# A change to a kernel

A Trainium2 kernel in raw Bass. Each change is traced through the code before it is run; then its result is given, and at the end why.

## The inputs

From the reference program:

~~~python
D_MODEL = 1024
BATCH = 1
SEQ = 512
DEPTH = 1
D_MIX = D_MODEL
DA_HEADS = 4
DA_HEAD_DIM = 64
DA_VAL_DIM = 2 * DA_HEAD_DIM
DA_QK = DA_HEADS * 2 * DA_HEAD_DIM
DA_WIDTH = DA_HEADS * DA_VAL_DIM
ML_HEADS = 4
ML_HEAD_DIM = (D_MIX - DA_WIDTH) // ML_HEADS
ML_WIDTH = ML_HEADS * ML_HEAD_DIM
ML_CONV = 4
ML_CHUNK = 64
IN_SPLITS = (DA_QK, DA_QK, DA_WIDTH, ML_WIDTH, ML_WIDTH, ML_WIDTH, ML_WIDTH, ML_HEADS, ML_HEADS)
N_IN = sum(IN_SPLITS)
MEM_LEN = 256
X_HEADS = 4
X_HEAD_DIM = D_MODEL // X_HEADS
N_GROUPS = 4
EXPERTS_PER_GROUP = 8
N_EXPERTS = N_GROUPS * EXPERTS_PER_GROUP
TOP_K = 2
D_EXPERT = 512
MOE_BLOCK = 128
Q_BLOCK = 128
ROPE_THETA = 10000.0
EPS = 1e-6
DEPTH_2 = 2
N_A = DEPTH_2 // 2
N_B = DEPTH_2 - N_A
CONV_CH = D_MODEL
CONV_W = 3
HEAD_DIM = 64
N_HEADS = D_MODEL // HEAD_DIM
N_KV_HEADS = 4
GROUP = N_HEADS // N_KV_HEADS
WINDOW = 128
BLOCK = 128
ROT_DIM = HEAD_DIM // 4
ROPE_THETA_2 = 500000.0
NEG_INF = -1e30
_drawn_inputs = setup_inputs
def setup_inputs(seed=0):
    out = dict(first_inputs(seed))
    for name, value in second_inputs(seed + 1).items():
        if name != "x":
            out[name + "_2"] = value
    return out
def setup_inputs(seed=0):
    import zlib
    import numpy as np
    out = dict(_drawn_inputs(seed))
    spreads = {}
    factors = {'ml_conv_b': 2.809,
     'ml_norm_g': 2.915,
     'norm_x_g': 4.585,
     'norm_mem_g': 5.724,
     'b_router_group': 3.744,
     'b_router_expert': 4.88,
     'ln_a_2': 2.677,
     'ln_kv_2': 8.0,
     'k_norm_2': 8.0,
     'ln_b_2': 8.0,
     'q_norm_2': 8.0,
     'sinks_2': 64.0}
    for name, (base, spread) in spreads.items():
        noise = np.random.default_rng([zlib.crc32(name.encode()), seed]).standard_normal(out[name].shape)
        drawn = base * np.exp(spread * noise) if base else spread * noise
        out[name] = jnp.asarray(drawn.astype(out[name].dtype))
    for name, factor in factors.items():
        out[name] = (out[name] * factor).astype(out[name].dtype)
    return out
~~~

## The kernel

This version passes the check below. Parts that the changes do not touch are left out, as marked.

~~~python
import math
from contextlib import ExitStack
import numpy as np
import concourse.bass as bass
from concourse import mybir
F32 = mybir.dt.float32
F32R = mybir.dt.float32r
BF16 = mybir.dt.bfloat16
I32 = mybir.dt.int32
U32 = mybir.dt.uint32
ALU = mybir.AluOpType
ACT = mybir.ActivationFunctionType
AX = mybir.AxisListType
P = 128
D = 1024
SEQ = 512
NT = SEQ // P
KD = D // P
MEM = 256
MT = MEM // P
HEADS = 4
DA_DIM = 64
# ... lines 23 to 27 left out
GROUPS = 4
EXPERTS = 32
PER_GROUP = EXPERTS // GROUPS
SLOTS = 64
TILES = SEQ // SLOTS
OVER = 2 * SEQ // SLOTS - 1
ITEMS = EXPERTS + OVER
NOWHERE = 4096.0
WH = 16
# ... lines 37 to 39 left out
CHUNK = 4096
HALF = CHUNK // 2
# ... lines 42 to 45 left out
CONST_AT = {}
# ... lines 47 to 51 left out
def shape_constants():
    c = np.zeros((P, CONST_N), np.float32)
    def put(name, a):
        at, n = CONST_AT[name]
# ... lines 56 to 87 left out
def first_plan():
    plan = [(("x_t", k), "dve") for k in range(KD)]
# ... lines 90 to 119 left out
    for i in range(16 + 2):
        if i < 16:
            plan.append((("xs", i), "act"))
        if i >= 2:
# ... lines 124 to 134 stand in the diff
    for half in range(2):
        for name, by in (("c", "act"), ("u", "dve"), ("z", "act"), ("b", "dve")):
            plan += [((name, j), by) for j in range(4 * half, 4 * half + 4)]
# ... lines 138 to 180 left out
        self.filled = filled
        self.after = after
        self.emptied = of_engine
def number(opened, closed, by, base, act0, dve0):
    assert sorted(map(str, opened)) == sorted(map(str, closed))
    count, emptied = {"act": act0, "dve": dve0}, {}
# ... lines 187 to 189 left out
    filled = {what: base + n + 1 for n, what in enumerate(closed)}
    uses = {}
    for n, what in enumerate(opened):
        last = opened[n - 8] if n >= 8 else None
        after = (by[last], emptied[last]) if last else None
# ... lines 195 to 202 left out
def build(nc, a, out):
# ... lines 204 to 206 left out
    U, act1, dve1 = number(order1, order1, dict(plan1), 0, 0, 0)
    V, _, _ = number(*second_plan(), n1, act1, dve1)
    ctx = ExitStack()
    with ctx:
# ... lines 211 to 213 left out
        def sem(name):
            if name not in sems:
                sems[name] = ctx.enter_context(nc.semaphore(name))
            return sems[name]
# ... lines 218 to 223 left out
        ring = [region(f"ring{i}", CHUNK) for i in range(5)]
        X = sb("X", NT * D)
        XN = region("XN", NT * D)
        HT = region("HT", KD * SEQ)
        A0 = region("A0", KD * SEQ)
        A1 = region("A1", KD * (SEQ + CONV1 - 1))
        B0 = sb("B0", NT * SEQ)
        B1 = sb("B1", NT * HEADS * (P + 1))
        B2 = sb("B2", NT * SEQ)
        E = region("E", NT * SEQ)
# ... lines 234 to 241 left out
        y_dram = nc.dram_tensor("y_dram", (4 * SEQ, 512), F32).ap()
        def const(name, rows=P):
            at, n = CONST_AT[name]
            return cst[0:rows, at:at + n]
        ident = const("ident")
        taken = [0]
        def col(n):
            at = taken[0]
# ... lines 250 to 252 left out
        g_mix, g_x, g_mem, g_ffn, g_a, g_kv, g_b = (col(KD) for _ in range(7))
# ... lines 254 to 258 left out
        router_b = col(GROUPS + EXPERTS)
        k_gain, q_gain, sink, sink_hr, sink_neg = col(WD), col(WD), col(WH), col(WH), col(WH)
        ss, ms, root, rstd = col(80), col(80), col(80), col(80)
# ... lines 262 to 266 left out
        def f3(t, shape, at=0):
            n = int(np.prod(shape))
            v = t[:, at:at + n]
            if len(shape) == 2:
                return v.rearrange("p (a b) -> p a b", a=shape[0])
            return v.rearrange("p (a b c) -> p a b c", a=shape[0], b=shape[1])
        x_rows, xn, hT = f3(X, (NT, D)), f3(XN, (NT, D)), f3(HT, (KD, SEQ))
# ... lines 274 to 283 left out
        yT = f3(XN, (KD, SEQ))
# ... lines 285 to 294 left out
        mem_rows = f3(A1, (MT, D))
        memT, mem_lo = f3(A0, (KD, MEM)), f3(A0, (KD, MEM), KD * MEM)
        lowT = f3(ring[4], (KD, SEQ))
# ... lines 298 to 305 stand in the diff
        xgT = [f3(B0, (4, 2, SLOTS), 512 * b) for b in range(2)]
        gT = [f3(B0, (4, SLOTS), 1024 + 256 * b) for b in range(2)]
        sil = [B1[:, 0:512], B1[:, 512:1024]]
        gg = [B1[:, 1024:1536], B1[:, 1536:2048]]
        tab_w = B2[:, 2 * ITEMS:3 * ITEMS]
        router_w = f3(B2, (KD, GROUPS + EXPERTS), 256)
        sel1h = f3(B2, (2, NT, EXPERTS), 600)
        selb = f3(B2, (NT, EXPERTS), 860)
        rw = B2[:, 1000:2048]
        tab_g, tab_s = ints[:, 0:ITEMS], ints[:, ITEMS:2 * ITEMS]
        idx_g = [ints[:, 2 * ITEMS + q:2 * ITEMS + q + 1] for q in range(4)]
# ... lines 317 to 319 left out
        dve_n, pool_n = [0], [0]
        act_step, dve_step, pool_step = sem("act_step"), sem("dve_step"), sem("pool_step")
        bank_filled = sem("bank_filled")
        emptied = {"act": sem("emptied_by_act"), "dve": sem("emptied_by_dve")}
        def wait_emptied(eng, use):
            eng.wait_ge(emptied[use.by], use.emptied)
        def then_own(eng, ins, step, n):
            n[0] += 1
            ins.then_inc(step, 1)
            eng.wait_ge(step, n[0])
        def w_cols(w, c0, n=512):
            return w.rearrange("(p k) n -> p k n", k=KD)[:, :, c0:c0 + n]
        def w_nat(w, c0, n=512):
            return w.rearrange("(k p) n -> p k n", p=P)[:, :, c0:c0 + n]
        lg = f3(rw, (NT, GROUPS + EXPERTS), 0)
        el = f3(rw, (NT, PER_GROUP), 224)
        dif, pexp = f3(rw, (NT, 8), 256), f3(rw, (NT, 8), 320)
        tmp_g, tmp_e = f3(rw, (NT, GROUPS), 288), f3(rw, (NT, PER_GROUP), 352)
        most_g, most_1, most_2, chosen_g = (rw[:, 160 + NT * n:160 + NT * (n + 1)] for n in range(4))
# ... lines 339 to 349 stand in the diff
        g_fin = B0[:, 0:D]
        cbuf, zbuf = f3(B2, (4, SEQ)), f3(B0, (4, SEQ))
        vbuf = f3(B1, (4, SEQ + CONV2 - 1))
# ... lines 353 to 367 left out
        def add_chunk(name, src, us, last, by_half=True):
            chunk_no[name] = len(chunk_list)
            chunk_list.append((src, us[last].filled, by_half))
# ... lines 371 to 377 left out
        for n in range(2):
            add_chunk(f"xk{n}", w_cols(a["w_xk"][0], 512 * n), U, ("xk", 4 * n + 3))
        for n in range(2):
            add_chunk(f"xv{n}", w_cols(a["w_xv"][0], 512 * n), U, ("xv", n, MT - 1))
# ... lines 382 to 388 stand in the diff
                add_chunk(f"{name}{n}", w_cols(w_a, D * f + 512 * n), V, (name, 4 * n + 3))
        for n in range(2):
            add_chunk(f"wa{n}", w_nat(a["w_out_a_2"][0], 512 * n), V, ("wa", n, 3), n == 0)
# ... lines 392 to 403 left out
        def quarter(g, high):
            at = HALF * (g % 2)
# ... lines 406 to 421 left out
        we_loaded = [[sem(f"we_loaded{b}{j}") for j in range(3)] for b in range(3)]
        def expert_weights(e):
            one = lambda w: w[0, bass.ds(e, 1)]
            return [one(a["w1"]).rearrange("o (h p k) n -> p (o h) (k n)", h=2, p=P),
                    one(a["w3"]).rearrange("o (h p k) n -> p (o h) (k n)", h=2, p=P),
                    one(a["w2"]).rearrange("o (p k) n -> p (o k n)", p=P)]
        def as_expert(t, j):
            return f3(t, (2, 2048)) if j < 2 else t[:, 0:CHUNK]
        def w_slot_as(b, j):
            return as_expert(w_slot[b][j], j)
        block = ctx.enter_context(nc.Block())
        @block.sync
        def _(sp):
# ... lines 435 to 442 left out
            for c in range(first_chunks):
# ... lines 444 to 447 left out
                if c == 0:
                    sp.dma_start(w_gates, w_cols(w_in, 3584, 8)).then_inc(sem("w_gates_loaded"), 16)
                if c == 1:
                    for dst, name, k in ((g_x, "norm_x_g", KD), (g_mem, "norm_mem_g", KD), (g_ffn, "norm_ffn_g", KD),
                                         (g_a, "ln_a_2", KD), (g_b, "ln_b_2", KD)):
                        sp.dma_start(dst, a[name][0].rearrange("(p k) -> p k", k=k)).then_inc(sem("more_loaded"), 16)
                    sp.dma_start(g_kv, a["ln_kv_2"].rearrange("(p k) -> p k", k=KD)).then_inc(sem("more_loaded"), 16)
# ... lines 455 to 458 left out
            for b in range(2):
                for j, src in enumerate(expert_weights(b)):
                    if b == 0 and j == 2:
                        sp.wait_ge(bank_filled, U["mem_t", KD // 2 - 1].filled)
                    elif b == 0:
                        wait_half_read(sp, 2 * chunk_no["xw0"] + 1)
                    else:
                        wait_half_read(sp, 2 * chunk_no["xw1"] + 1)
                    sp.dma_start(w_slot_as(b, j), src).then_inc(we_loaded[b][j], 16)
# ... lines 468 to 474 stand in the diff
            def load_expert(e, slot, before):
                for j, src in enumerate(expert_weights(e)):
# ... lines 477 to 484 stand in the diff
                    load_expert(2 * i + b, 1 - b, 2 * i + b - 1)
            for n, c in enumerate(("u0", "c0")):
                sp.wait_ge(h_done, EXPERTS - 1 + n)
                for h in range(2):
                    load_half(2 * chunk_no[c] + h)
            wait_emptied(sp, U["table",])
            n = sp.value_load(over_n, min_val=0, max_val=OVER)
            with sp.If(n > 0):
                with sp.Fori(0, OVER) as k:
                    sp.wait_ge(sem("y_ready"), k + EXPERTS)
                    e = sp.value_load(over_e[0:1, bass.ds(k, 1)], min_val=0, max_val=EXPERTS - 1)
                    for j, src in enumerate(expert_weights(e)):
                        sp.dma_start(as_expert(over_slot[j], j), src).then_inc(sem("ov_w_loaded"), 16)
            sp.wait_ge(sem("rows_stored"), 1)
            sp.wait_ge(sem("pe_left_experts"), 1)
# ... lines 500 to 517 left out
        def _(pool):
# ... lines 519 to 563 left out
            for t in range(NT):
                pool.dma_start(x_rows[:, t, :], a["x"][0, P * t:P * t + P, :]).then_inc(sem("x_again"), 16)
            low_parts(chunk_no["xk0"], first_chunks)
            pool.wait_ge(bank_filled, U["xs", 15].filled)
            rg = a["w_router_group"][0].rearrange("(p k) n -> p k n", k=KD)
            re = a["w_router_expert"][0].rearrange("(p k) n -> p k n", k=KD)
            pool.dma_start(router_w[:, :, 0:GROUPS], rg).then_inc(sem("router_loaded"), 16)
            pool.dma_start(router_w[:, :, GROUPS:], re).then_inc(sem("router_loaded"), 16)
            for t in range(NT):
# ... lines 573 to 602 stand in the diff
                    b = q % 2
                    if not last:
# ... lines 605 to 616 left out
            with pool.If(n > 0):
                with pool.Fori(1, OVER + 1) as k:
                    index(idx_g[0], tab_g[:, bass.ds(k + (EXPERTS - 1), 1)], sem("ov_gather_idx"), k)
# ... lines 620 to 636 left out
        def _(pe):
            done = [0]
            def fill(us, *what):
                u = us[what]
                assert u.opened == done[0], what
                done[0] += 1
                if u.after:
                    pe.wait_ge(emptied[u.after[0]], u.after[1])
                return bank[u.bank]
            def gemm(o, lhs, rhs, n=KD):
                for k in range(n):
                    last = pe.matmul(o, lhs(k), rhs(k), start=(k == 0), stop=(k == n - 1))
                return last.then_inc(bank_filled, 1)
# ... lines 650 to 654 left out
            def split_gemm(o, lhs, rhs):
                for k in range(KD):
                    last = passes(o, lhs, rhs, k, k == 0, k == KD - 1)
                return last.then_inc(bank_filled, 1)
# ... lines 659 to 663 left out
            def chunk(name):
                c = chunk_no[name]
                wait_split(pe, c, 1)
                return weights(c)
# ... lines 668 to 680 left out
            def to_rows(name, us, fills, hi, lo):
                gemm_by_half(name, us, fills, 512, lambda m, part, k: (hi[:, k, P * m:P * m + P], lo[:, k, P * m:P * m + P]),
                             lambda m, part, k: part(k))
# ... lines 684 to 688 left out
            def turn(us, name, src, ready):
                for k in range(KD):
                    o = fill(us, name, k)
                    for t in range(NT):
                        if k == 0:
                            pe.wait_ge(ready, t + 1)
                        last = pe.transpose(o[:, P * t:P * t + P], src[:, t, k:D:KD], ident)
                    last.then_inc(bank_filled, 1)
# ... lines 697 to 805 left out
            for i in range(16 + 2):
# ... lines 807 to 811 left out
                if i >= 2:
# ... lines 813 to 819 left out
                    if t == NT - 1:
                        wait_emptied(pe, U["xp", j])
                        for d in range(2):
                            c0 = MEM * h + P * d
# ... lines 824 to 846 stand in the diff
            pe.wait_ge(emptied["act"], act1)
            pe.wait_ge(emptied["dve"], dve1)
            h_done, y_done, xg_turned, g_turned = sem("h_done"), sem("y_done"), sem("xg_turned"), sem("g_turned")
# ... lines 850 to 865 left out
            def down(b, slot):
                w = as_expert(slot[2], 2).rearrange("p (k n) -> p k n", k=4)
                for k in range(4):
                    for hf in range(2):
                        last = pe.matmul(bank[6 + b][64 * hf:64 * hf + 64, :], gT[b][:, k, :],
                                         w[:, k, 512 * hf:512 * hf + 512], start=(k == 0), stop=(k == 3),
                                         skip_group_check=True)
# ... lines 873 to 880 left out
            def step_hidden(i, b):
                slot, held = slot_of(i, b)
# ... lines 883 to 886 left out
            def step_down(i, b, first=False):
                e = 2 * i + b
                slot, held = slot_of(i, b)
# ... lines 890 to 1008 left out
            for i in range(16 + 3):
# ... lines 1010 to 1024 left out
                if 2 <= i < 18:
# ... lines 1026 to 1028 left out
                    for kt in window_tiles(j):
                        o = fill(V, "wp", j, kt)
                        for q in range(4):
                            c0 = P * (kt - (nb == 0))
# ... lines 1033 to 1053 left out
        def _(act):
            done = emptied["act"]
            def filled(u):
                act.wait_ge(bank_filled, u.filled)
                return bank[u.bank]
            summed = [0]
            def sums(src, t, c, out_=None):
                n = summed[0]
                summed[0] += 1
                if out_ is None:
# ... lines 1064 to 1071 stand in the diff
                    for h in range(2):
                        high_half(name, h)
            def high_half(name, h):
# ... lines 1075 to 1079 left out
                if name in chunk_gain:
                    gain = chunk_gain[name]
                    for k in range(4):
                        last = act.activation(r32(hi[:, k, :]), raw[:, k, :], ACT.Copy,
                                              scale=gain[:, 4 * h + k:4 * h + k + 1])
# ... lines 1085 to 1092 left out
            act.wait_ge(sem("one_ready"), 1)
            act.activation(root[:, 79:80], ms[:, 79:80], ACT.Sqrt)
# ... lines 1095 to 1101 stand in the diff
                act.activation(r32(hT[:, k, :]), o[:, :], ACT.Copy, scale=g_mix[:, k:k + 1])\
# ... lines 1103 to 1105 left out
                act.activation(r32(hi), lo, ACT.Copy).then_inc(sem("dq_high_ready"), 1)
            high_parts("dk")
            for j in range(HEADS):
                o = filled(U["qk", j])
                act.activation(qkT[:, j, :], o[:, :], ACT.Copy).then_inc(done, 1)
# ... lines 1111 to 1125 left out
            for i in range(16 + 3):
                if i < 16 and i % 4 == 0:
                    high_parts(("mk", "mv", "mo", "wo0")[i // 4])
                if i < 16:
# ... lines 1130 to 1134 left out
                    for m in range(2):
                        c = 2 * (i % 2) + m
                        o = filled(U["ds", i, m])
                        act.activation(e_buf[:, i % 2, m, 0:n], o[:, 0:n], ACT.Exp, bias=neg[:, c:c + 1],
                                       scale=DA_DIM ** -0.5, accum_out=zsum[:, c:c + 1]).then_inc(done, 1)
                    if i < 8:
                        o = filled(U["proj", i])
                        act.activation(mqkT[:, i, :], o[:, :], ACT.Copy).then_inc(done, 1)
                    elif i >= 12:
                        o = filled(U["proj", i])
                        act.activation(moT[:, i - 12, :], o[:, :], ACT.Copy).then_inc(done, 1)
                if i >= 3:
# ... lines 1147 to 1149 left out
                    act.activation(o_rows[:, qb, h, :], o[:, 0:P], ACT.Copy).then_inc(act_step, 1)
                    act.wait_ge(act_step, 2 + j)
                    act.activation(o[:, 0:P], o[:, 0:P], ACT.Square, accum_out=ss[:, 32 + j:33 + j]).then_inc(done, 1)
                if i == 11:
                    act.wait_ge(sem("conv_done"), 8)
# ... lines 1155 to 1161 stand in the diff
                o = filled(U["m_row", h])
                act.wait_ge(sem("diag_ready"), h + 1)
# ... lines 1164 to 1172 left out
                    act.activation(d_buf[:, n % 2, 0:P], arg_diag[:, h % 2, P * kb:P * kb + P], ACT.Exp,
                                   bias=bias).then_inc(sem("d_ready"), 1)
# ... lines 1175 to 1181 stand in the diff
            for m in range(8):
                if m < 4:
                    o = filled(U["y_t", m])
                    act.activation(r32(yT[:, m, :]), o[:, :], ACT.Copy, scale=g_sub_s)\
                       .then_inc(sem("high_ready"), 1)
# ... lines 1187 to 1193 stand in the diff
                sums(x_rows, t, 8 + t)
            act.wait_ge(sem("more_loaded"), 16 * 8)
            for k in range(KD // 2):
                o = filled(U["mem_t", k])
                for kk in range(2):
# ... lines 1199 to 1205 stand in the diff
                    high_parts("xv0")
                o = filled(U["xk", m])
                act.activation(xkT[:, m, :], o[:, 0:MEM], ACT.Copy).then_inc(done, 1)
            high_cols(U, "x1_t", g_x)
            high_parts("xv1")
            for n in range(2):
                if n == 1:
                    high_parts("xq0")
                for t in range(MT):
                    o = filled(U["xv", n, t])
                    act.activation(xv_rows[:, t, 512 * n:512 * n + 512], o[:, :], ACT.Copy).then_inc(done, 1)
            high_parts("xq1")
            for m in range(8):
# ... lines 1219 to 1221 left out
                act.activation(xqT[:, m, :], o[:, :], ACT.Copy).then_inc(done, 1)
            high_parts("xw1")
            for i in range(16 + 2):
# ... lines 1225 to 1232 left out
                if i >= 2 and (i - 2) % NT == NT - 1:
                    for d in range(2):
# ... lines 1235 to 1247 stand in the diff
            def silu(b):
                return act.activation(sil[b][SLOTS:P, :], bank[2 + b][0:SLOTS, :], ACT.Silu)
            def gated_cols(b):
                return act.activation(gT[b], bank[4 + b][:, 0:4 * SLOTS].rearrange("p (k s) -> p k s", k=4), ACT.Copy)
            def pair(i, first=False):
                for b in range(2):
                    e = 2 * i + b
                    act.wait_ge(h_done, e + 1)
# ... lines 1256 to 1259 left out
                    if not first:
                        act.wait_ge(sem("y_done"), e - 1)
# ... lines 1262 to 1265 left out
            act.wait_ge(sem("y_done"), EXPERTS)
            wait_emptied(act, U["table",])
# ... lines 1268 to 1276 left out
            for t in range(NT + 1):
                if t < NT:
                    act.wait_ge(sem("x3_ready"), t + 1)
                    sums(x_rows, t, 16 + t)
# ... lines 1281 to 1287 stand in the diff
                   .then_inc(sem("x4_ready"), 1)
            high_cols(V, "x4_t", g_a)
            for n in range(2):
                js = range(4 * n, 4 * n + 4)
                for j in js:
# ... lines 1293 to 1295 left out
                    act.activation(cbuf[:, j % 4, :], o[:, :], ACT.Copy).then_inc(done, 1)
# ... lines 1297 to 1303 left out
                for j in js:
                    wait_emptied(act, V["b", j])
                    act.activation(r32(yT[:, j, :]), y2_lo[:, j, :], ACT.Copy).then_inc(sem("high_ready"), 1)
                high_parts(("u1", "wa1")[n])
            def high_tile(t):
                for b in range(2):
                    o = filled(V["x5_t", t, b])
                    act.activation(r32(hT[:, 4 * b:4 * b + 4, P * t:P * t + P]),
                                   o[:, :].rearrange("p (k q) -> p k q", k=4), ACT.Copy).then_inc(sem("high_ready"), 1)
# ... lines 1313 to 1319 stand in the diff
                        high_half("kv", t // 2)
            high_half("q0", 0)
            high_tile(NT - 1)
            high_half("q0", 1)
            for t in range(NT):
                o = filled(V["kv", t])
                act.activation(k_rows[:, WKV * t:WKV * t + WKV, :], o[:, 0:256].rearrange("p (g d) -> p g d", g=WKV),
# ... lines 1327 to 1333 stand in the diff
                    o = filled(V["q", n, t])
                    act.wait_ge(sem("sq_used"), NT * n + t + 1)
# ... lines 1336 to 1342 stand in the diff
                act.activation(zT[:, m, :], o[:, :], ACT.Silu).then_inc(done, 1)
            high_half("wb0", 0)
            for p in range(8):
                o = filled(V["q_t", p])
                act.activation(q2T[:, p, :], o[:, :], ACT.Copy).then_inc(done, 1)
# ... lines 1348 to 1351 left out
            def high_of(j):
# ... lines 1353 to 1355 left out
                act.activation(r32(v(yT2)), v(lowT), ACT.Copy).then_inc(sem("high_ready"), 1)
# ... lines 1357 to 1382 left out
        def _(dve):
            done = emptied["dve"]
            def filled(u):
                dve.wait_ge(bank_filled, u.filled)
                return bank[u.bank]
            def own(ins):
                then_own(dve, ins, dve_step, dve_n)
            ss_total, ms_total = [0], [0]
            def rstds(n_sums, spans):
                ss_total[0] += n_sums
                ms_total[0] += 1
                if n_sums:
                    dve.wait_ge(sem("ss_ready"), ss_total[0])
                for c0, c1, width in spans:
                    last = dve.tensor_scalar(ms[:, c0:c1], ss[:, c0:c1], 1.0 / width, EPS, ALU.mult, ALU.add)
                last.then_inc(sem("ms_ready"), 1)
                dve.wait_ge(sem("root_ready"), ms_total[0])
                own(dve.reciprocal(rstd[:, spans[0][0]:spans[-1][1]], root[:, spans[0][0]:spans[-1][1]]))
            def normalise(c0, ready):
                for t in range(NT):
                    dve.tensor_scalar(xn[:, t, :], x_rows[:, t, :], rstd[:, c0 + t:c0 + t + 1], None, ALU.mult)\
                       .then_inc(ready, 1)
# ... lines 1405 to 1587 left out
            def add_rows(us, name):
                for n in range(2):
                    for t in range(NT):
                        o = filled(us[name, n, t])
                        v = x_rows[:, t, 512 * n:512 * n + 512]
                        dve.tensor_tensor(v, o[:, :], v, ALU.add).then_inc(done, 1)
# ... lines 1594 to 1607 left out
            for i in range(16 + 2):
# ... lines 1609 to 1614 left out
                if 1 <= i <= 16:
                    j = i - 1
                    c = j % 8
                    wait_emptied(dve, U["xs", j])
# ... lines 1619 to 1621 left out
                if i >= 2:
# ... lines 1623 to 1629 left out
                    if t == NT - 1:
                        for d in range(2):
                            o = filled(U["xo", h, d])
                            wait_high()
# ... lines 1634 to 1648 stand in the diff
            def columns(n):
                return const("item_row")[:, 0:n].unsqueeze(1).to_broadcast([P, NT, n])
            def first_max(vals, n, most, index, tmp):
# ... lines 1652 to 1656 left out
            first, second = ea[:, 0:NT], ea[:, NT:2 * NT]
# ... lines 1658 to 1668 left out
            own(dve.tensor_tensor(sel8, const("item_row")[:, 0:EXPERTS].unsqueeze(1).to_broadcast([P, 2 * NT, EXPERTS]),
                                  ea.unsqueeze(2).to_broadcast([P, 2 * NT, EXPERTS]), ALU.is_equal))
            dve.tensor_tensor(selb, sel1h[:, 0], sel1h[:, 1], ALU.add).then_inc(sem("chosen_ready"), 1)
            dve.tensor_tensor(dif[:, :, 0:GROUPS], groups, over(most_g, GROUPS), ALU.subtract)
            dve.tensor_tensor(dif[:, :, GROUPS], most_2, most_1, ALU.subtract).then_inc(sem("dif_ready"), 1)
# ... lines 1674 to 1678 left out
            for c in range(2):
                last = dve.tensor_scalar(toks[:, NT * c:NT * c + NT], const("tok_col"), SEQ * c - NOWHERE, None, ALU.add)
            own(last)
            for c in range(2):
# ... lines 1683 to 1709 stand in the diff
            own(dve.tensor_tensor(item, item, ovb, ALU.mult))
            own(dve.tensor_tensor(item, item, ea, ALU.add))
            own(dve.scalar_tensor_tensor(slot, jt, -float(SLOTS), rk, ALU.mult, ALU.add))
            def each(v, n):
                return v.unsqueeze(2).to_broadcast([P, 2 * NT, n])
            dve.tensor_tensor(oh_slot, const("slot_row").unsqueeze(1).to_broadcast([P, 2 * NT, P]), each(slot, P),
# ... lines 1716 to 1724 stand in the diff
                                  ovend[0:1, :].unsqueeze(1).to_broadcast([1, OVER + 1, EXPERTS]), ALU.is_ge))
            own(dve.tensor_reduce(over_row, over_cmp.rearrange("p (k e) -> p k e", e=EXPERTS), AX.X, ALU.add))
# ... lines 1727 to 1730 left out
            dve.tensor_copy(tab_w, o[:, 2 * ITEMS:3 * ITEMS]).then_inc(done, 1)
            wait_emptied(dve, U["table",])
# ... lines 1733 to 1743 left out
                    dve.wait_ge(sem("h_done"), e - 1)
# ... lines 1745 to 1753 left out
                dve.wait_ge(sem("y_done"), e + 1)
# ... lines 1755 to 1802 left out
               .then_inc(sem("ms_ready"), 1)
# ... lines 1804 to 1989 left out
~~~

## The check

Each version is built for the chip and then run in the instruction-level simulator with its race detector on. The run must end, and the outputs must be finite and agree with the reference within bounds. A version can fail by a data race, a semaphore race, a deadlock, NaN or inf, wrong values, a read of memory that it has not written, or a refusal by the build. The simulator fills memory that was never written with NaN and refuses most reads of bytes that still belong to an earlier tile.

## Change 1, to the kernel above

~~~diff
--- before.py
+++ after.py
@@ -124,11 +124,15 @@
             plan.append((("xp", i - 2), "dve"))
             if (i - 2) % NT == NT - 1:
                 plan += [(("xo", (i - 2) // NT, d), "dve") for d in range(2)]
-    plan += [(("xw", n, t), "dve") for n in range(2) for t in range(NT)]
-    plan += [(("x2_t", k), "act" if k % 2 == 0 else "dve") for k in range(KD)]
-    plan += [(("route", t), "dve") for t in range(NT)]
-    plan += [(("rank", t), "dve") for t in range(NT)] + [(("count",), "dve")]
-    plan += [(("table",), "dve")]
+    plan += [(("xw", 0, t), "dve") for t in range(NT)]
+    for t in range(NT + 2):
+        if t < NT:
+            plan.append((("xw", 1, t), "dve"))
+        if t >= 2:
+            plan.append((("route", t - 2), "dve"))
+        if 1 <= t <= NT:
+            plan += [(("x2_t", t - 1, 0), "act"), (("x2_t", t - 1, 1), "dve")]
+    plan += [(("rank",), "dve"), (("table",), "dve")]
     return plan
 def second_plan():
     plan = [(("x4_t", k), "dve") for k in range(KD)]
@@ -298,8 +302,9 @@
         y2_lo = f3(A0, (KD, SEQ))
         xqT, xkT, xv_rows = f3(A0, (KD, SEQ)), f3(B2, (KD, MEM)), f3(B0, (MT, D))
         xe = f3(E, (4, MEM))
+        xn2, spare2 = f3(A0, (NT, D)), f3(B1, (2, D))
         pT = f3(B1, (2, MT, SEQ))
-        w_slot = [[ring[1], ring[3], A1], [ring[0], ring[2], ring[4]], [A0, HT, XN]]
+        w_slot = [[ring[1], ring[3], A1], [ring[0], ring[2], ring[4]], [XN, HT, A0]]
         over_slot = w_slot[2]
         xg = [E[:, 0:512], E[:, 512:1024], B0[:, 1536:2048], B2[:, 1024:1536]]
         y_sb = [E[:, 1024:1536], E[:, 1536:2048]]
@@ -339,11 +344,14 @@
         sel8 = f3(B2, (2 * NT, EXPERTS), 600)
         of_group = f3(E, (NT, GROUPS, PER_GROUP), 1280)
         of_choice, of_choice8 = f3(E, (2, NT, EXPERTS), 1280), f3(E, (2 * NT, EXPERTS), 1280)
-        rk, ovb, ea, slot, item, comb, tokg, toks = (rw[:, 384 + 8 * n:392 + 8 * n] for n in range(8))
+        rk, ovb, ea, slot, item, tokg, toks, comb = (rw[:, 384 + 8 * n:392 + 8 * n] for n in range(8))
+        values = f3(rw, (3, 2 * NT), 424)
         r4b, zg, half5 = (rw[:, 448 + 4 * n:452 + 4 * n] for n in range(3))
         oh_slot, oh_item = f3(B1, (2 * NT, P)), f3(B0, (2 * NT, 3, ITEMS))
         is_item = f3(rw, (2 * NT, ITEMS), 480)
         cnt, nov, ovend, ovbase, zero32 = (E[:, 1024 + EXPERTS * n:1024 + EXPERTS * (n + 1)] for n in range(5))
+        cnt_steps = f3(E, (EXPERTS, TILES - 1), 1536)
+        rk_steps = f3(E, (2 * NT, TILES - 1), 1760)
         over_cmp = E[0:1, 1280:1280 + (OVER + 1) * EXPERTS]
         over_row = E[0:1, 1900:1900 + OVER + 1]
         y_back = [f3(XN if t < 2 else A0, (2, D), 2048 * (t % 2)) for t in range(NT)]
@@ -382,7 +390,7 @@
         for n in range(2):
             add_chunk(f"xq{n}", w_cols(a["w_xq"][0], 512 * n), U, ("xq", 4 * n + 3))
         for n in range(2):
-            add_chunk(f"xw{n}", w_nat(a["w_xo"][0], 512 * n), U, ("xw", n, 3))
+            add_chunk(f"xw{n}", w_nat(a["w_xo"][0], 512 * n), U, ("xw", n, 3), n == 0)
         first_chunks = len(chunk_list)
         for n in range(2):
             for f, name in ((1, "c"), (2, "u"), (3, "z"), (0, "b")):
@@ -468,7 +476,7 @@
             h_done, y_done = sem("h_done"), sem("y_done")
             for j, src in enumerate(expert_weights(2)):
                 if j < 2:
-                    sp.wait_ge(bank_filled, U[(("xs", 15), ("route", NT - 1))[j]].filled)
+                    sp.wait_ge(bank_filled, U[(("xw", 1, NT - 1), ("route", NT - 1))[j]].filled)
                 else:
                     sp.wait_ge(sem("xn_stored"), 16 * 2 * NT)
                 sp.dma_start(w_slot_as(2, j), src).then_inc(we_loaded[2][j], 16)
@@ -477,8 +485,14 @@
                     sp.wait_ge(h_done if j < 2 else y_done, before)
                     sp.wait_ge(we_loaded[1][2], 16)
                     sp.dma_start(w_slot_as(slot, j), src).then_inc(we_loaded[slot][j], 16)
-            load_expert(3, 0, 1)
-            load_expert(4, 1, 2)
+            for held, slot in ((1, 0), (2, 1)):
+                sp.wait_ge(h_done, held)
+                for j in range(2):
+                    sp.wait_ge(we_loaded[1][2], 16)
+                    sp.dma_start(w_slot_as(slot, j), expert_weights(2 + held)[j]).then_inc(we_loaded[slot][j], 16)
+            for held, slot in ((1, 0), (2, 1)):
+                sp.wait_ge(y_done, held)
+                sp.dma_start(w_slot_as(slot, 2), expert_weights(2 + held)[2]).then_inc(we_loaded[slot][2], 16)
             load_expert(5, 0, 4)
             with sp.Fori(3, EXPERTS // 2) as i:
                 for b in range(2):
@@ -573,30 +587,31 @@
                 pool.wait_ge(sem("x2n_ready"), t + 1)
                 for hf in range(2):
                     pool.dma_start(xn_dram[512 * hf + P * t:512 * hf + P * t + P, :],
-                                   xn[:, t, 512 * hf:512 * hf + 512]).then_inc(sem("xn_stored"), 16)
+                                   xn2[:, t, 512 * hf:512 * hf + 512]).then_inc(sem("xn_stored"), 16)
             pool.wait_ge(bank_filled, U["xo", HEADS - 1, 1].filled)
             for b in range(3):
                 then_own(pool, pool.memset(xg[b], 0.0), pool_step, pool_n)
             pool.wait_ge(sem("xn_stored"), 16 * 2 * NT)
             wait_emptied(pool, U["table",])
-            then_own(pool, pool.memset(xg[3], 0.0), pool_step, pool_n)
             xg_turned, y_ready = sem("xg_turned"), sem("y_ready")
-            first_idx, gather_idx, scatter_idx = sem("first_idx"), sem("gather_idx"), sem("scatter_idx")
+            gather_idx, scatter_idx = sem("gather_idx"), sem("scatter_idx")
             def index(dst, src, written, value):
                 pool.tensor_copy(dst, src).then_inc(written, 1)
                 pool.wait_ge(sem("xn_stored"), 16 * 2 * NT)
                 pool.wait_ge(written, value)
-            def gather_rows(q, s="xg_loaded"):
+            def gather_rows(q, s="xg_loaded", at=None):
+                at = idx_g[q] if at is None else at
                 pool.indirect_dma_start(xg[q], None, xn_dram,
-                                        bass.IndirectOffsetOnAxis(ap=idx_g[q].bitcast(U32), axis=0),
+                                        bass.IndirectOffsetOnAxis(ap=at.bitcast(U32), axis=0),
                                         bounds_check=2 * SEQ - 1, oob_is_err=False).then_inc(sem(f"{s}{q}"), 16)
             def scatter_rows(b):
                 pool.indirect_dma_start(y_dram, bass.IndirectOffsetOnAxis(ap=idx_s[b].bitcast(U32), axis=0),
                                         y_sb[b], None, bounds_check=4 * SEQ - 1, oob_is_err=False)\
                     .then_inc(sem(f"y_stored{b}"), 16)
             for q in range(4):
-                index(idx_g[q], tab_g[:, q:q + 1], first_idx, q + 1)
-                gather_rows(q)
+                if q == 3:
+                    then_own(pool, pool.memset(xg[3], 0.0), pool_step, pool_n)
+                gather_rows(q, at=tab_g[:, q:q + 1])
             def four(i, last):
                 for q in range(4):
                     e = 4 * i + q
@@ -824,23 +839,41 @@
                             gemm(fill(U, "xo", h, d)[:, :], lambda k: xv_rows[:, k, c0:c0 + P],
                                  lambda k: pT[:, h % 2, k, :], MT)
             wait_emptied(pe, U["xo", HEADS - 1, 1])
-            for n in range(2):
-                to_rows(f"xw{n}", U, [("xw", n, t) for t in range(NT)], yT, lowT)
-            turn(U, "x2_t", xn, sem("x2n_ready"))
-            wait_emptied(pe, U["x2_t", 6])
-            wait_emptied(pe, U["x2_t", 7])
-            pe.wait_ge(sem("router_loaded"), 32)
-            for t in range(NT):
-                gemm(fill(U, "route", t)[:, 0:GROUPS + EXPERTS], lambda k: hT[:, k, P * t:P * t + P],
-                     lambda k: router_w[:, k, :])
+            to_rows("xw0", U, [("xw", 0, t) for t in range(NT)], yT, lowT)
+            def turn_x2(t):
+                pe.wait_ge(sem("x2n_ready"), t + 1)
+                for b in range(2):
+                    o = fill(U, "x2_t", t, b)
+                    for k in range(4):
+                        last = pe.transpose(o[:, P * k:P * k + P], xn2[:, t, 4 * b + k:D:KD], ident)
+                    last.then_inc(bank_filled, 1)
+            def route(t):
+                o = fill(U, "route", t)
+                for b in range(2):
+                    wait_emptied(pe, U["x2_t", t, b])
+                pe.wait_ge(sem("router_scaled"), 1)
+                gemm(o[:, 0:GROUPS + EXPERTS], lambda k: hT[:, k, P * t:P * t + P], lambda k: router_w[:, k, :])
+            w = chunk("xw1")
+            for t in range(NT + 2):
+                if t < NT:
+                    split_gemm(fill(U, "xw", 1, t)[:, :],
+                               lambda k: (yT[:, k, P * t:P * t + P], lowT[:, k, P * t:P * t + P]), w)
+                if t >= 2:
+                    route(t - 2)
+                if 1 <= t <= NT:
+                    turn_x2(t - 1)
+            o = fill(U, "rank")
             pe.wait_ge(sem("chosen_ready"), 1)
-            for t in range(NT):
-                o = fill(U, "rank", t)
-                for s in range(t + 1):
-                    last = pe.matmul(o[:, 0:EXPERTS], const("ones") if s < t else const("before"), selb[:, s, :],
-                                     start=(s == 0), stop=(s == t))
-                last.then_inc(bank_filled, 1)
-            gemm(fill(U, "count")[:, 0:EXPERTS], lambda k: const("ones"), lambda k: selb[:, k, :], NT)
+            def counted(c0, table, s0, s1, first=False, last=False):
+                return pe.matmul(o[:, c0:c0 + EXPERTS * (s1 - s0)], const(table),
+                                 selb[:, s0:s1, :].rearrange("p t e -> p (t e)"), start=first, stop=last,
+                                 skip_group_check=True)
+            counted(EXPERTS, "ones", 0, 4, first=True)
+            counted(2 * EXPERTS, "ones", 0, 3)
+            counted(3 * EXPERTS, "ones", 0, 2)
+            counted(4 * EXPERTS, "ones", 0, 1)
+            counted(0, "before", 0, 1, first=True)
+            counted(EXPERTS, "before", 1, 4, last=True).then_inc(bank_filled, 1)
             o = fill(U, "table")
             pe.wait_ge(sem("onehots_ready"), 1)
             gemm(o[:, 0:3 * ITEMS], lambda s: oh_slot[:, s, :], lambda s: oh_item[:, s].rearrange("p v i -> p (v i)"), 2 * NT)
@@ -1064,8 +1097,10 @@
                     act.wait_ge(sem("ss_ready"), n - 1)
                     out_ = E[:, D * (n % 2):D * (n % 2) + D]
                 act.activation(out_, src[:, t, :], ACT.Square, accum_out=ss[:, c:c + 1]).then_inc(sem("ss_ready"), 1)
-            def roots(n, c0, c1):
-                act.wait_ge(sem("ms_ready"), n)
+            rooted = [0]
+            def roots(c0, c1):
+                rooted[0] += 1
+                act.wait_ge(sem("ms_ready"), rooted[0])
                 act.activation(root[:, c0:c1], ms[:, c0:c1], ACT.Sqrt).then_inc(sem("root_ready"), 1)
             def high_parts(*names):
                 for name in names:
@@ -1095,7 +1130,7 @@
             for t in range(NT):
                 act.wait_ge(sem(f"x_loaded{t}"), 16)
                 sums(x_rows, t, t, xn[:, t, :])
-                roots(1 + t, t, t + 1)
+                roots(t, t + 1)
             act.wait_ge(sem("consts_loaded"), 32)
             for k in range(KD):
                 o = filled(U["x_t", k])
@@ -1155,7 +1190,7 @@
                     for m in range(8):
                         act.activation(mqkT[:, m, :], mqkT[:, m, :], ACT.Silu).then_inc(sem("silu_ready"), 1)
             high_parts("wo1")
-            roots(5, 32, 48)
+            roots(32, 48)
             wait_emptied(act, U["gates_t",])
             act.activation(em, mT, ACT.Exp, scale=-1.0).then_inc(sem("em_ready"), 1)
             for h in range(HEADS):
@@ -1175,7 +1210,7 @@
             wait_emptied(act, U["proj", 15])
             for m in range(HEADS):
                 act.activation(moT[:, m, :], moT[:, m, :], ACT.Sigmoid).then_inc(sem("sig_ready"), 1)
-            roots(6, 48, 64)
+            roots(48, 64)
             act.wait_ge(sem("mem_loaded"), 16)
             for t in range(MT):
                 sums(mem_rows, t, NT + t)
@@ -1187,7 +1222,7 @@
                 else:
                     wait_emptied(act, U["y_t", m])
                     act.activation(r32(yT[:, m, :]), lowT[:, m, :], ACT.Copy).then_inc(sem("high_ready"), 1)
-            roots(7, NT, NT + MT)
+            roots(NT, NT + MT)
             high_parts("xk0")
             for t in range(NT):
                 wait_emptied(act, U["wo", 1, t])
@@ -1199,7 +1234,7 @@
                     last = act.activation(r32(memT[:, 2 * k + kk, :]), o[:, MEM * kk:MEM * kk + MEM], ACT.Copy,
                                           scale=g_mem[:, 2 * k + kk:2 * k + kk + 1])
                 last.then_inc(sem("high_ready"), 1)
-            roots(8, 8, 8 + NT)
+            roots(8, 8 + NT)
             high_parts("xk1")
             for m in range(8):
                 if m == 4:
@@ -1235,13 +1270,16 @@
                         o = filled(U["xo", (i - 2) // NT, d])
                         act.activation(r32(yT[:, 2 * ((i - 2) // NT) + d, :]), o[:, :], ACT.Copy)\
                            .then_inc(sem("high_ready"), 1)
-            for t in range(NT):
-                wait_emptied(act, U["xw", 1, t])
-                sums(x_rows, t, 12 + t)
-            roots(9, 12, 12 + NT)
-            for k in range(0, KD, 2):
-                o = filled(U["x2_t", k])
-                act.activation(hT[:, k, :], o[:, :], ACT.Copy, scale=g_ffn[:, k:k + 1]).then_inc(done, 1)
+            for t in range(NT + 1):
+                if t < NT:
+                    wait_emptied(act, U["xw", 1, t])
+                    sums(x_rows, t, 12 + t, spare2[:, t % 2, :])
+                if t >= 1:
+                    o = filled(U["x2_t", t - 1, 0])
+                    act.activation(hT[:, 0:4, P * t - P:P * t], o[:, :].rearrange("p (k q) -> p k q", k=4), ACT.Copy)\
+                       .then_inc(done, 1)
+                if t < NT:
+                    roots(12 + t, 13 + t)
             act.wait_ge(sem("dif_ready"), 1)
             act.activation(pexp[:, :, 0:GROUPS + 1], dif[:, :, 0:GROUPS + 1], ACT.Exp).then_inc(sem("pexp_ready"), 1)
             h_done, g_turned = sem("h_done"), sem("g_turned")
@@ -1281,7 +1319,7 @@
                 if t >= 1:
                     act.wait_ge(sem("x3g_ready"), t)
                     sums(x_rows, t - 1, 20 + t - 1)
-            roots(10, 16, 16 + 2 * NT)
+            roots(16, 16 + 2 * NT)
             for t in range(NT):
                 act.wait_ge(sem("x4n_ready"), t + 1)
                 act.activation(x_rows[:, t, :], x_rows[:, t, :], ACT.Copy, scale=rstd[:, 16 + t:17 + t])\
@@ -1313,7 +1351,7 @@
             for t in range(NT):
                 wait_emptied(act, V["wa", 1, t])
                 sums(x_rows, t, 24 + t, spare5[:, t % 2, :])
-                roots(11 + t, 24 + t, 25 + t)
+                roots(24 + t, 25 + t)
                 if t >= 1:
                     high_tile(t - 1)
                     if t == 1 or t == 3:
@@ -1327,7 +1365,7 @@
                                ACT.Copy)
                 act.activation(v_rows2[:, t, :], o[:, 256:512], ACT.Copy)
                 act.activation(sq_buf[:, t, 0:256], o[:, 0:256], ACT.Square).then_inc(done, 1)
-            roots(15, 0, 16)
+            roots(0, 16)
             for n in range(2):
                 high_parts(("q1", "zz0")[n])
                 for t in range(NT):
@@ -1336,7 +1374,7 @@
                     act.activation(q_rows[:, t, 512 * n:512 * n + 512], o[:, :], ACT.Copy)
                     act.activation(sq_buf[:, t, :], o[:, :], ACT.Square).then_inc(done, 1)
                     if n == 1:
-                        roots(16 + t, 16 + WH * t, 16 + WH * t + WH)
+                        roots(16 + WH * t, 16 + WH * t + WH)
             high_parts("zz1")
             for m in range(4):
                 o = filled(V["zz", m])
@@ -1634,15 +1672,29 @@
                             dve.tensor_tensor(r32(lowT[:, 2 * h + d, :]), o[:, :], r32_read(yT[:, 2 * h + d, :]),
                                               ALU.subtract)\
                                .then_inc(done, 1)
-            add_rows(U, "xw")
-            rstds(NT, [(12, 12 + NT, D)])
-            normalise(12, sem("x2n_ready"))
-            for k in range(1, KD, 2):
-                o = filled(U["x2_t", k])
-                dve.tensor_scalar(hT[:, k, :], o[:, :], g_ffn[:, k:k + 1], None, ALU.mult).then_inc(done, 1)
+            def add_row(name, n, t):
+                o = filled(U[name, n, t])
+                v = x_rows[:, t, 512 * n:512 * n + 512]
+                dve.tensor_tensor(v, o[:, :], v, ALU.add).then_inc(done, 1)
             for t in range(NT):
-                o = filled(U["route", t])
-                dve.tensor_tensor(lg[:, t, :], o[:, 0:GROUPS + EXPERTS], router_b, ALU.add).then_inc(done, 1)
+                add_row("xw", 0, t)
+            dve.wait_ge(sem("router_loaded"), 32)
+            dve.tensor_tensor(router_w, router_w, g_ffn.unsqueeze(2).to_broadcast([P, KD, GROUPS + EXPERTS]), ALU.mult)\
+               .then_inc(sem("router_scaled"), 1)
+            for t in range(NT + 2):
+                if t < NT:
+                    add_row("xw", 1, t)
+                if t >= 2:
+                    o = filled(U["route", t - 2])
+                    dve.tensor_tensor(lg[:, t - 2, :], o[:, 0:GROUPS + EXPERTS], router_b, ALU.add).then_inc(done, 1)
+                if 1 <= t <= NT:
+                    o = filled(U["x2_t", t - 1, 1])
+                    dve.tensor_copy(hT[:, 4:8, P * t - P:P * t], o[:, :].rearrange("p (k q) -> p k q", k=4))\
+                       .then_inc(done, 1)
+                if t < NT:
+                    rstds(1, [(12 + t, 13 + t, D)])
+                    dve.tensor_scalar(xn2[:, t, :], x_rows[:, t, :], rstd[:, 12 + t:13 + t], None, ALU.mult)\
+                       .then_inc(sem("x2n_ready"), 1)
             wait_emptied(dve, U["route", NT - 1])
             def over(v, n):
                 return v.unsqueeze(2).to_broadcast([P, NT, n])
@@ -1683,27 +1735,25 @@
                 last = dve.tensor_scalar(tokg[:, NT * c:NT * c + NT], const("tok_col"), -NOWHERE, None, ALU.add)
             own(last)
             own(dve.tensor_scalar(half5[:, 0:1], const("half_col"), 0.5, None, ALU.mult))
-            for t in range(NT):
-                o = filled(U["rank", t])
-                dve.tensor_tensor(of_choice[:, :, t, :], o[:, 0:EXPERTS].unsqueeze(1).to_broadcast([P, 2, EXPERTS]),
-                                  sel1h[:, :, t, :], ALU.mult).then_inc(done, 1)
-            wait_emptied(dve, U["rank", NT - 1])
+            o = filled(U["rank",])
+            own(dve.tensor_tensor(of_choice, o[:, 0:NT * EXPERTS].rearrange("p (t e) -> p t e", t=NT).unsqueeze(1)
+                                  .to_broadcast([P, 2, NT, EXPERTS]), sel1h, ALU.mult))
+            dve.tensor_copy(cnt, o[:, NT * EXPERTS:(NT + 1) * EXPERTS]).then_inc(done, 1)
             own(dve.tensor_reduce(rk, of_choice8, AX.X, ALU.add))
-            o = filled(U["count",])
-            dve.tensor_copy(cnt, o[:, 0:EXPERTS]).then_inc(done, 1)
-            wait_emptied(dve, U["count",])
+            wait_emptied(dve, U["rank",])
+            steps = const("item_row")[:, 1:TILES]
+            dve.scalar_tensor_tensor(cnt_steps, cnt.unsqueeze(2).to_broadcast([P, EXPERTS, TILES - 1]), 1.0 / SLOTS,
+                                     steps.unsqueeze(1).to_broadcast([P, EXPERTS, TILES - 1]), ALU.mult, ALU.is_gt)
+            own(dve.scalar_tensor_tensor(rk_steps, rk.unsqueeze(2).to_broadcast([P, 2 * NT, TILES - 1]), 1.0 / SLOTS,
+                                         steps.unsqueeze(1).to_broadcast([P, 2 * NT, TILES - 1]), ALU.mult, ALU.is_ge))
             own(dve.memset(zero32, 0.0))
-            own(dve.tensor_scalar(nov, cnt, float(SLOTS), None, ALU.is_gt))
-            for j in range(2, TILES):
-                own(dve.scalar_tensor_tensor(nov, cnt, float(SLOTS * j), nov, ALU.is_gt, ALU.add))
+            jt = slot
+            own(dve.tensor_reduce(jt, rk_steps, AX.X, ALU.add))
+            own(dve.tensor_reduce(nov, cnt_steps, AX.X, ALU.add))
             own(dve.tensor_tensor_scan(ovend, nov, zero32, 0.0, ALU.add, ALU.add))
             own(dve.tensor_tensor(ovbase, ovend, nov, ALU.subtract))
             own(dve.tensor_tensor(of_choice8, ovbase.unsqueeze(1).to_broadcast([P, 2 * NT, EXPERTS]), sel8, ALU.mult))
             own(dve.tensor_reduce(ovb, of_choice8, AX.X, ALU.add))
-            jt = slot
-            own(dve.tensor_scalar(jt, rk, float(SLOTS), None, ALU.is_ge))
-            for j in range(2, TILES):
-                own(dve.scalar_tensor_tensor(jt, rk, float(SLOTS * j), jt, ALU.is_ge, ALU.add))
             own(dve.tensor_tensor(item, jt, ovb, ALU.add))
             own(dve.scalar_tensor_tensor(item, item, EXPERTS - 1.0, ea, ALU.add, ALU.subtract))
             own(dve.tensor_scalar(ovb, jt, 1.0, None, ALU.min))
@@ -1716,9 +1766,9 @@
                               ALU.is_equal)
             own(dve.tensor_tensor(is_item, const("item_row").unsqueeze(1).to_broadcast([P, 2 * NT, ITEMS]),
                                   each(item, ITEMS), ALU.is_equal))
-            for n, v in enumerate((tokg, toks, comb)):
-                last = dve.tensor_tensor(oh_item[:, :, n, :], is_item, each(v, ITEMS), ALU.mult)
-            last.then_inc(sem("onehots_ready"), 1)
+            dve.tensor_tensor(oh_item, is_item.unsqueeze(2).to_broadcast([P, 2 * NT, 3, ITEMS]),
+                              values.rearrange("p n s -> p s n").unsqueeze(3).to_broadcast([P, 2 * NT, 3, ITEMS]), ALU.mult)\
+               .then_inc(sem("onehots_ready"), 1)
             own(dve.tensor_copy(over_n, ovend[0:1, EXPERTS - 1:EXPERTS]))
             own(dve.tensor_tensor(over_cmp.rearrange("p (k e) -> p k e", e=EXPERTS),
                                   const("item_row", 1)[:, 0:OVER + 1].unsqueeze(2).to_broadcast([1, OVER + 1, EXPERTS]),
~~~

### Trace

**Step 1. The hunks in order.**
- `first_plan`: xw1, route and x2_t are interleaved, x2_t has two banks per tile, and there is one `rank` bank with no `count`.
- Aliases: `xn2` on A0, `spare2` on B1; `w_slot[2]` becomes [XN, HT, A0].
- rw: `comb` moves last and `values` is at 424. E gains `cnt_steps` at 1536 and `rk_steps` at 1760.
- `xw` chunks: by_half is now only true for n == 0.
- sp: waits for expert 2 change, and the loads of experts 3 and 4 are reordered.
- pool: stores from `xn2`, drops `first_idx`, gathers directly with `tab_g`.
- pe: per-tile loop, and `counted` builds ranks and count in one bank.
- act: `roots` counts itself, with per-tile sums, copies and roots.
- dve: `router_scaled`, per-tile loop, one rank read, stepped comparisons, broadcast `oh_item`.

**Step 2. Do the plan and the three engines agree?**
At t=0 the plan opens xw(1,0). At t=1 it opens xw(1,1), x2_t(0,0), x2_t(0,1). At t=2 it opens xw(1,2), route 0, x2_t(1,·). At t=5 only route 3 opens. PE issues `split_gemm`, `route(t - 2)`, `turn_x2(t - 1)` in that order, so the `opened` assertion holds. DVE takes add_row, route, x2_t half 1, which is the plan's DVE order. ACT takes only half 0, in tile order.
Is there a cycle? At t=1 DVE waits for x2_t(0,1), which needs `x2n_ready` 1, given at DVE's t=0. Route 0 needs both copies of tile 0: ACT makes its copy at its t=1 before `roots`, and DVE at its t=1. At t=5 only route 3 remains, with its copies made at t=4. No cycle is visible.

**Step 3. Square sums and roots.**
`rstds(1, ...)` raises `ss_total` by one per tile, four in all, as the former `rstds(NT, ...)` did. ACT calls `sums` for tile t and then `roots(12 + t, 13 + t)`. The numbers 1 to 9 formerly given to roots now come from the counter: 4 calls, then 5, 6, 7, 8, then four here. DVE's `ms_ready` adds once per `rstds`, so the counts stay paired.

**Step 4. Aliases.**
Could `xn2` on A0 overwrite a live `xqT`? Tile 0 is written after xw(1,0) fills, and PE completes matmuls in program order (the Trainium skill's "TensorE: Matmul & The Clock Gate"), so the score matmuls are over. `spare2` covers B1 0:2048, where pT lived; its write follows `wait_emptied(act, U["xw", 1, t])`, after the xo matmuls. XN still holds yT, and sp waits for xw(1,3) filled before loading it. HT waits for route 3 filled. A0 waits for `xn_stored` at 128, while PE's x2 turns precede the route that the preceding sp wait saw. These close.

**Step 5. Router scaling and layout.**
Gain is moved into the weights: router_w[p,k,:] times g_ffn[p,k], with hT left unscaled, gives the same product. PE waits on `router_scaled`. For half b, `xn2[:, t, 4 * b + k:D:KD]` gives column block k, copied to hT[:, 4b+k, tile]. Correct.

**Step 6. Rw and E ranges.**
tokg, toks, comb are indices 5, 6, 7: 424, 432, 440, matching `values` 424:448. cnt_steps is 32*7=224, 1536:1760; rk_steps is 8*7=56, 1760:1816; over_row starts at 1900. over_cmp 1280:1792 overlaps them, but both reduces are waited for through `own` before it is written. The thresholds cnt/64 > j and rk/64 >= j for j 1..7 are exact, since 1/64 is a power of two.

**Step 7. The rank bank.**
Wanted for tile t: ones times sel of the tiles before t, plus before times sel t, in block t; block 4 is the total. By hand, with blocks of 32 columns:
- `counted(EXPERTS, "ones", 0, 4, first=True)`: clears the bank's bits, writes columns 32:160. Blocks 1..4 = S0, S1, S2, S3.
- from 64, tiles 0..2: blocks 2..4 add S0, S1, S2.
- from 96, tiles 0..1: blocks 3, 4 add S0, S1.
- from 128, tile 0: block 4 adds S0.
Now block 1 = S0, block 2 = S1+S0, block 3 = S2+S1+S0, block 4 = all four. All as wanted.
- `counted(0, "before", 0, 1, first=True)`: writes columns 0:32 with the start flag.
- `counted(EXPERTS, "before", 1, 4, last=True)`: columns 32:128, no start flag.

Does the second start harm blocks 1..3? The Trainium skill's "PSUM — Partial Sum Buffer" says a `first_mm` matmul clears the written bits of the whole 2 KiB bank over the quadrants it writes, not only its own columns. Output has 128 partitions, so every quadrant is covered. Bits of 32:160 become clear while data stays. The last matmul finds clear bits at 32:128 and overwrites: block t = B_t alone for t = 1, 2, 3. Block 4 is not touched again and keeps the right count. No other line restores the sums.

**Step 8. What follows from wrong ranks?**
DVE reads columns 0:128 as ranks and 128:160 as `cnt`. A token of tile 1 with no earlier same-expert token in its tile gets rank 0, as does such a token of tile 0. With 1024 choices over 32 experts, several tokens share one (item, slot) for nearly every expert. `oh_slot` and `oh_item` then sum them in the table gemm. Each entry is token − 4096, so two colliding entries sum to at most about −6100 before the table's offset is restored (those lines are left out). An offset of 4096, which an empty entry needs to be out of range, gives a negative index. `bitcast(U32)` with `bounds_check=4 * SEQ - 1, oob_is_err=False` drops that row silently.
So rows of `y_dram` belonging to colliding tokens are never scattered. `y_dram` is a fresh `dram_tensor`, and no printed line fills it. The later read into `y_back` would meet never-written bytes, which hold NaN. If a left-out line clears `y_dram`, the result is finite and wrong instead.

**Step 9. Remaining places.**
Expert loads 3 and 4: slot 0 is reloaded after h_done 1 and y_done 1, slot 1 after 2 and 2, the same thresholds as before. The pool's direct use of `tab_g` follows `wait_emptied(pool, U["table",])`; the write of `tab_g` itself is left out. xg[3]'s memset on B2 1024:1536 is waited for by `then_own` before its gather. `oh_item`'s broadcast has one zero-stride axis on each input and covers 8 by 3 by 47, matching its shape. None adds an earlier failure.

**Step 10. Weighing.**
The second start in the rank bank is certain on every schedule: ranks of tiles 1..3 lose their earlier-tile counts. No order or space fault precedes it. The first visible symptom should be NaN from unscattered `y_dram` rows, with plain wrong values the next most likely.

Verdict before the run: it produces NaN or inf (chance of passing: 9 in 100).

### Result

The version produced NaN or inf.

~~~text
NonfiniteError: y_dram has 119808 nan elements, 91.40625%
~~~

## Trying a fix

Steps 7 and 8 found it: the 119808 NaN elements in `y_dram` fit 234 unscattered rows of 512, and 91.40625% gives a 131072-element read, 256 rows. `counted(0, "before", 0, 1, first=True)` is the fault; the shared bank needs exactly one start, on its first matmul.

~~~diff
--- before.py
+++ after.py
@@ -873,5 +873,5 @@
             counted(3 * EXPERTS, "ones", 0, 2)
             counted(4 * EXPERTS, "ones", 0, 1)
-            counted(0, "before", 0, 1, first=True)
+            counted(0, "before", 0, 1)
             counted(EXPERTS, "before", 1, 4, last=True).then_inc(bank_filled, 1)
             o = fill(U, "table")
~~~

The opening `ones` matmul clears the whole bank's bits in all four quadrants. Columns 0:32 are then still clear, so the patched matmul overwrites them, and the last one adds to the sums in 32:128. Ranks become unique and every row should be scattered. No count or space total changes. The remaining risk is a value fault in the rearranged expert loads or aliases, or a race behind the `y_dram` read, hidden by the NaN. Chance of passing: 88 in 100.

The patched version passed the check.

The run confirms the patch in the simulator; the patched version was not run on a chip. The patch cures the fault and gives up nothing of the change: one rank bank and six matmuls remain. The cause's "exactly one start" is too strict: tile 0's `counted(0, "before", 0, 1, first=True)` issued first, before the starting `ones` matmul, would also do, since nothing later adds to its columns.

## Why change 1 failed

By the Trainium skill's page "PSUM — Partial Sum Buffer", a starting matmul clears the written bits of the whole 2 KiB bank over the quadrants that it writes, and keeps the data. A later matmul without a start overwrites wherever the bits are clear.

Before the change, `fill(U, "rank", t)` and `fill(U, "count")` each took a bank of their own, so each start had only its own sums in reach. The chip clears the same bits and raises no error, so it would route wrongly too (not run).

The trace in hindsight. The forecast was right. Step 7 decided it by walking the six `counted` calls against the bits of the whole bank, and Step 8 carried the wrong ranks to unwritten rows of `y_dram`. Step 8 rested on left-out lines for restoring the offset and for whether anything clears `y_dram`; the message settles that unwritten rows were met, but not the exact index arithmetic. The patched version, which differs by one argument, settles the remaining doubts of Steps 2 to 6 and 9 for the simulator only.

To carry over. When several matmul groups are packed into one PSUM bank at different columns, follow the written bits of the whole bank through every `start`. A start on other columns turns a later accumulation onto sums already in that bank into an overwrite, in the quadrants that the start writes.
